# Two residual layers of mixers and gated feed-forward with final RMS norm

A Trainium2 kernel in Tile, and a series of changes to it. Each change is traced through the code, then its result is given.

The kernel keeps the residual `h` and its transposed high/low split `X` in SBUF and passes them through two mixers and two feed-forward layers, ending in a scaled store. Weights stream through `load` and `split`: a DMA fills a `raw` tile, ScalarE rounds it to `whi`, VectorE forms the remainder `wlo`, and TensorE accumulates three products per operand pair in PSUM. In `ffn`, `block` runs four `F` banks on plain products, while the generator `seven` replaces eight products of a group by seven, using operand differences from `combine` and weight sums from `total`. Tiles share slots by tag, and a slot passes on once all accesses to its tile are done. The scheduler derives the semaphore waits between engines and DMAs from the recorded reads and writes of each tile.

## The inputs

The reference program's inputs, by name, type and shape:

~~~text
x: float32 [1, 256, 2048]
ab_norm: float32 [1, 2048]
ab_w_in: float32 [1, 2048, 6160]
ab_conv_qkv: float32 [1, 4, 3072]
ab_a_log: float32 [1, 8]
ab_dt_bias: float32 [1, 8]
ab_out_norm: float32 [1, 128]
ab_lru_conv_w: float32 [1, 4, 1024]
ab_lru_conv_b: float32 [1, 1024]
ab_lru_wa: float32 [1, 8, 128, 128]
ab_lru_ba: float32 [1, 1024]
ab_lru_wx: float32 [1, 8, 128, 128]
ab_lru_bx: float32 [1, 1024]
ab_lru_lambda: float32 [1, 1024]
ab_w_out: float32 [1, 2048, 2048]
cd_norm: float32 [1, 2048]
cd_w_in: float32 [1, 2048, 6152]
cd_f_bias: float32 [1, 8]
cd_w_out: float32 [1, 2048, 2048]
ffn_norm: float32 [2, 2048]
ffn_w_gate: float32 [2, 2048, 5632]
ffn_w_up: float32 [2, 2048, 5632]
ffn_w_down: float32 [2, 5632, 2048]
final_norm: float32 [2048]
~~~

## The kernel

This version passes the check below. Parts that the changes do not touch are left out, as marked.

~~~python
import concourse.bass as bass
from concourse import mybir
from concourse.mybir import dt
F32, F32R, I32 = dt.float32, dt.float32r, dt.int32
AF = mybir.ActivationFunctionType
ALU = mybir.AluOpType
AX = mybir.AxisListType
PSUM = bass.MemoryType.PSUM
D = 2048
T = 256
NK = D // 128
NH = 8
FF = 5632
NJ = FF // 128
NB = FF // 512
EPS = 1e-6
SCALE = 128 ** -0.5
_COLS = [("n0", 16), ("n1", 16), ("n2", 16), ("n3", 16), ("cq", 96), ("cl", 32), ("clb", 8),
         ("lba", 8), ("lbx", 8), ("lam", 8), ("on", 1), ("alog", 8), ("dtb", 8), ("fb", 8)]
COL, _o = {}, 0
for _n, _w in _COLS:
    COL[_n] = (_o, _o + _w)
    _o += _w
NCOL = _o
_TABS = [("ident", 128), ("e16", 16), ("e8", 8), ("ones", 128), ("vm", 128), ("u", 128), ("mz", 128), ("mneg", 128), ("mb", 128),
# ... lines 26 to 30 left out
NTAB = _o
NTAB0 = 152
HB = 8
class Phase:
    def tile(self, *a, **k):
        return self.pool.tile(*a, **k)
def body(tc, A, out):
    nc = tc.nc
    PE, S, V, G = nc.tensor, nc.scalar, nc.vector, nc.gpsimd
    from contextlib import ExitStack
    es = ExitStack()
    pool = lambda name, bufs, **kw: es.enter_context(tc.tile_pool(name=name, bufs=bufs, **kw))
# ... lines 43 to 46 left out
    wl = pool("wl", 3)
    acc = pool("acc", 4, space=PSUM)
    msp = pool("msp", 4, space=PSUM)
    mx, ogp = Phase(), Phase()
    loads, more = [0], []
    def phase(mixer):
        st = ExitStack()
        sub = lambda name, bufs: st.enter_context(tc.tile_pool(name=name, bufs=bufs))
        ogp.pool = sub("og" if mixer else "hid", 3 if mixer else 1)
        mx.pool = sub("mx" if mixer else "fx", 1)
        more[:] = [] if mixer else [1]
        return st
    def ms(shape, name):
        return msp.tile(shape, F32, tag="ms", name=name)
    h = res.tile([128, 2, D], F32, name="h")
    X = res.tile([128, NK, 2, T], F32R, name="X", tag="X")
    tab = cst.tile([128, NTAB], F32, name="tab")
    col = cst.tile([128, NCOL], F32, name="col")
    nc.sync.dma_start(col[:, 0:16], A["col"][:, 0:16])
    with tc.tile_pool(name="warm", bufs=1) as wp:
        wz = wp.tile([128, 256], F32, name="wz")
        V.memset(wz, 0.0)
        S.activation(wz[:, 0:1], wz[:, 1:2], AF.Copy)
        Pz = ms([128, 256], "Pz")
        for _ in range(11):
            PE.matmul(Pz, wz[:, 128:256], wz[:, 0:256], start=True, stop=True)
    tb = {n: tab[:, a:b] for n, (a, b) in TAB.items()}
    cl = {n: col[:, a:b] for n, (a, b) in COL.items()}
    def rsqrt(y, x, tmp):
        V.tensor_scalar(out=tmp.bitcast(I32), in0=x.bitcast(I32), scalar1=1, scalar2=None, op0=ALU.logical_shift_right)
        V.tensor_scalar(out=y.bitcast(I32), in0=tmp.bitcast(I32), scalar1=-1, scalar2=0x5F3759DF,
                        op0=ALU.mult, op1=ALU.add)
        for _ in range(3):
            V.tensor_tensor(out=tmp, in0=y, in1=y, op=ALU.mult)
            V.scalar_tensor_tensor(out=tmp, in0=tmp, scalar=-0.5, in1=x, op0=ALU.mult, op1=ALU.mult)
            V.scalar_tensor_tensor(out=y, in0=tmp, scalar=1.5, in1=y, op0=ALU.add, op1=ALU.mult)
    def log1p_exp_negabs(y, x, n, name):
        u = mx.tile([128, n], F32, name=name + "_u", tag="sm", bufs=12)
        z = mx.tile([128, n], F32, name=name + "_z", tag="sm", bufs=12)
        z2 = mx.tile([128, n], F32, name=name + "_z2", tag="sm", bufs=12)
        V.scalar_tensor_tensor(out=u, in0=x, scalar=-1.0, in1=x, op0=ALU.mult, op1=ALU.min)
        S.activation(u, u, AF.Exp)
        yield
        V.tensor_scalar_add(z, u, 2.0)
        V.reciprocal(z, z)
# ... lines 92 to 100 left out
    def start(gen, pace=2):
        if next(gen, tasks) is not tasks:
            tasks.append([count[0], gen, pace])
    def step(t):
        tasks.remove(t)
        if next(t[1], tasks) is not tasks:
            tasks.append([count[0], *t[1:]])
    def run(gen):
        while True:
            try:
                next(gen)
            except StopIteration as e:
                return e.value
    def need(what):
        while what not in done:
            step(tasks[0])
    def finish():
        while tasks:
            step(tasks[0])
    def tick():
        count[0] += 1
        n = 0
        for t in list(tasks):
            if count[0] - t[0] >= t[2] and n < 2:
                step(t)
                n += 1
    def load(src):
        loads[0] += 1
        if more and loads[0] % 4 == 0:
            raw = mx.tile([128, 1024], F32, name="raw4", tag="raw4", bufs=1)
        else:
            raw = wr.tile([128, 1024], F32, name="raw")
        nc.sync.dma_start(raw, src)
        return raw
    def split(raw):
        hi = wh.tile([128, 1024], F32R, name="whi")
        lo = wl.tile([128, 1024], F32R, name="wlo")
        S.copy(hi, raw)
        V.tensor_sub(lo, raw, hi.bitcast(F32))
        return hi, lo
    def unit(src):
        return split(load(src))
    def wstat(src, wide=False, mid=None):
        n = 2 if wide else 1
        P = acc.tile([128, n, T], F32, name="Pw", tag="acc")
        for u in range(2):
            hi, lo = (t.rearrange("p (k n) -> p k n", n=128) for t in unit(src[u]))
            for kk in range(8):
                k = 8 * u + kk
                if wide:
                    PE.matmul(P.rearrange("p a b -> p (a b)"), hi[:, kk], X[:, k].rearrange("p a b -> p (a b)"),
                              start=k == 0, stop=False)
                else:
                    PE.matmul(P[:, 0], hi[:, kk], X[:, k, 0], start=k == 0, stop=False)
                    PE.matmul(P[:, 0], hi[:, kk], X[:, k, 1], start=False, stop=False)
                PE.matmul(P[:, 0], lo[:, kk], X[:, k, 0], start=False, stop=k == NK - 1)
            if u == 1 and mid:
                mid()
            tick()
        return P if wide else P[:, 0]
    def first(srcs, w):
        xt = ogp.tile([128, NK, T], F32, name="xt", tag="og")
        Ps = [ms([128, T], "Pw") for _ in srcs]
        for q in range(4):
            ks, c = slice(4 * q, 4 * q + 4), slice(q % 2 * 512, q % 2 * 512 + 512)
            nc.sync.dma_start(xt[:, ks], A["xt"][:, ks])
            if q % 2 == 0:
                ws = [(wr.tile([128, 1024], F32, name="raw"), wh.tile([128, 1024], F32R, name="whi"),
                       wl.tile([128, 1024], F32R, name="wlo")) for _ in srcs]
# ... lines 170 to 174 left out
            for k in range(4 * q, 4 * q + 4):
                S.activation(X[:, k, 0], xt[:, k], AF.Copy, scale=w[:, k:k + 1])
                V.scalar_tensor_tensor(out=X[:, k, 1], in0=xt[:, k], scalar=w[:, k:k + 1], in1=X[:, k, 0].bitcast(F32),
                                       op0=ALU.mult, op1=ALU.subtract)
# ... lines 179 to 187 left out
    def scaled(P, name, scale=1.0, tag="t1", bufs=5):
        a = mx.tile([128, T], F32, name=name, tag=tag, bufs=bufs)
        S.copy(a, P[:, 1])
        V.tensor_tensor(out=a, in0=P[:, 0], in1=a, op=ALU.add)
        if scale == 1.0:
            V.tensor_tensor(out=a, in0=a, in1=nrm["rb"], op=ALU.mult)
        else:
            V.scalar_tensor_tensor(out=a, in0=a, scalar=scale, in1=nrm["rb"], op0=ALU.mult, op1=ALU.mult)
        return a
    def xstat(xk, srcs, tail=0):
        Ps = [acc.tile([128, 512], F32, name=f"Px{t}", tag="acc") for t in range(2)]
        n = len(srcs) * 2
        held = []
        for u, src in enumerate(srcs):
# ... lines 202 to 205 left out
            elif u < len(srcs) - 1:
                continue
            else:
                todo = [(*x, (t,)) for t in range(2) for x in held]
            for u1, (hi, lo), tt in todo:
                for kk in range(2):
                    k = 2 * u1 + kk
                    x = xk(k)
                    for t in tt:
                        ts = slice(t * 128, (t + 1) * 128)
                        PE.matmul(Ps[t], x[:, 0, ts], hi[:, kk], start=k == 0, stop=False)
                        PE.matmul(Ps[t], x[:, 0, ts], lo[:, kk], start=False, stop=False)
                        PE.matmul(Ps[t], x[:, 1, ts], hi[:, kk], start=False, stop=k == n - 1)
            tick()
        return Ps
    ssp = res.tile([128, 2, 4], F32, name="ssp")
    nrm = {}
    def sumsq(g, *ts):
        for t in ts or range(2):
            j = mx.tile([128, 512], F32, name="junk", tag="t2", bufs=2 if more else 4)
            S.activation(j, h[:, t, g * 512:(g + 1) * 512], AF.Square, accum_out=ssp[:, t, g:g + 1])
    def to_x(g, w, late=False):
        if late:
            yield
        for kt in range(4 * g, 4 * g + 4):
            P = ms([128, T], "Pt")
            for t in range(2):
                PE.transpose(P[:, t * 128:(t + 1) * 128], h[:, t, kt * 128:(kt + 1) * 128], tb["ident"])
            S.activation(X[:, kt, 0], P, AF.Copy, scale=w[:, kt:kt + 1])
            V.scalar_tensor_tensor(out=X[:, kt, 1], in0=P, scalar=w[:, kt:kt + 1], in1=X[:, kt, 0].bitcast(F32),
                                   op0=ALU.mult, op1=ALU.subtract)
    def rstd():
        x = mx.tile([128, 2], F32, name="rx", tag="sm", bufs=12)
        tmp = mx.tile([128, 2], F32, name="rt", tag="sm", bufs=12)
        rs = res.tile([128, 2], F32, name="rs", tag="rs", bufs=2)
        V.tensor_reduce(out=x, in_=ssp, axis=AX.X, op=ALU.add)
        V.tensor_scalar(out=x, in0=x, scalar1=1.0 / D, scalar2=EPS, op0=ALU.mult, op1=ALU.add)
        rsqrt(rs, x, tmp)
        nrm["rs"] = rs
    def rstd_rows():
        rs = nrm["rs"]
        dg = mx.tile([128, 2, 128], F32, name="dg", tag="t1", bufs=5)
        P = ms([128, 2, 128], "Prb")
        for t in range(2):
            V.tensor_scalar_mul(dg[:, t], tb["ident"], rs[:, t:t + 1])
            PE.matmul(P[:, t], tb["ones"], dg[:, t], start=True, stop=True)
        rb = res.tile([128, T], F32, name="rb", tag="rb", bufs=1)
        S.copy(rb, P.rearrange("p a b -> p (a b)"))
        nrm["rb"] = rb
    def out_proj(xk, srcs4, then=None, tail=0):
        for g in range(4):
            Ps = xstat(xk, srcs4(g), tail if g == 3 else 0)
            for t in range(2):
                hs = h[:, t, g * 512:(g + 1) * 512]
                V.tensor_tensor(out=hs, in0=Ps[t], in1=hs, op=ALU.add)
            if then:
                then(g)
    def norm_then(w):
        def f(g):
            sumsq(g)
            start(to_x(g, w, late=True))
            if g == 3:
                finish()
        return f
    def total(a, b, name):
        t = mx.tile([128, 1024], F32, name=name, tag="T", bufs=3)
        V.tensor_tensor(out=t, in0=a, in1=b, op=ALU.add)
        hi = mx.tile([128, 1024], F32R, name="thi", tag="thi", bufs=2)
        lo = mx.tile([128, 1024], F32R, name="tlo", tag="tlo", bufs=2)
        S.copy(hi, t)
        V.tensor_sub(lo, t, hi.bitcast(F32))
        return t, (hi, lo)
    def combine(x4):
        f = mx.tile([128, 4, T], F32, name="cf", tag="T", bufs=3)
        c = mx.tile([128, 4, 2, 128], F32, name="cc4", tag="T", bufs=3)
        r = mx.tile([128, 2, 4, 2, 128], F32R, name="comb", tag="comb", bufs=3)
        V.tensor_tensor(out=f, in0=x4[:, :, 0].bitcast(F32), in1=x4[:, :, 1].bitcast(F32), op=ALU.add)
        a11, a21, a12, a22 = (f[:, 2 * j:2 * j + 2, t * 128:(t + 1) * 128] for j in range(2) for t in range(2))
        for i, (x, y) in enumerate(((a21, a22), (a21, a11), (a22, c[:, 1]), (a12, c[:, 2]))):
            V.tensor_tensor(out=c[:, i], in0=x, in1=y, op=ALU.subtract)
        S.copy(r[:, 0], c)
        V.tensor_tensor(out=r[:, 1], in0=c, in1=r[:, 0].bitcast(F32), op=ALU.subtract)
        return r
    class Bank:
        def __init__(self, t, n):
            self.t, self.n, self.i = t, n, 0
        def add(self, A, B):
            hi, lo = (t.rearrange("p (k n) -> p k n", n=512) for t in B)
            for kk in range(2):
                xh, xl = A(kk)
                PE.matmul(self.t, xh, hi[:, kk], start=self.i == kk == 0, stop=False)
                PE.matmul(self.t, xh, lo[:, kk], start=False, stop=False)
                PE.matmul(self.t, xl, hi[:, kk], start=False, stop=kk == 1 and self.i == self.n - 1)
            self.i += 1
    def block(src, x, comb, nd, hooks, tail=0):
        plain = [(i, u) for m in range(nd) if m not in comb for u in (2 * m, 2 * m + 1) for i in range(2)]
        n, ns = len(plain) // 2, len(comb)
        F = [[Bank(acc.tile([128, 512], F32, name=f"F{t}{i}", tag="acc"), n + (ns if t * i == 0 else 0)) for i in range(2)]
             for t in range(2)]
        M = [Bank(ms([128, 512], f"M{j}"), ns) for j in range(4)]
        def xs(k, t):
            return [x(k)[:, j, t * 128:(t + 1) * 128] for j in range(2)]
        def seven(m):
            c = comb[m]()
            cx = lambda i: lambda kk: [c[:, j, i, kk] for j in range(2)]
            q = lambda j, t: lambda kk: xs(4 * m + 2 * j + kk, t)
            b11 = load(src(0, 2 * m))
            M[0].add(q(0, 0), split(b11))
            yield
            b12 = load(src(1, 2 * m))
            t, w = total(b11, b12, "T1")
            M[1].add(cx(0), w)
            yield
            b22 = load(src(1, 2 * m + 1))
            F[0][1].add(cx(3), split(b22))
            yield
            M[3].add(cx(1), total(b12, b22, "T3")[1])
            yield
            t, w = total(t, b22, "T2")
            M[2].add(cx(2), w)
            yield
            b21 = load(src(0, 2 * m + 1))
            F[0][0].add(q(1, 0), split(b21))
            yield
            F[1][0].add(q(1, 1), total(t, b21, "T4")[1])
            yield
        def ends():
            c1, v, w5, w7 = (mx.tile([128, 512], F32, name=f"e{i}", tag=f"e{i}", bufs=1) for i in range(4))
            S.copy(c1, M[0].t)
            for o, a, b, op in ((v, M[2], c1, ALU.subtract), (w5, M[1], v, ALU.add), (v, M[3], v, ALU.add), (w7, M[3], w5, ALU.add)):
                V.tensor_tensor(out=o, in0=a.t, in1=b, op=op)
            return [[c1, w5], [v, w7]]
        two = [seven(m) for m in comb]
        sevens = [two[i] for i in ((0,) * 7 if ns == 1 else (0,) * 7 + (1,) * 7)]
        lead, trail = 2, 3 if ns == 1 and nd > 3 else 2
        gaps = max(len(plain) - lead - trail, 1)
        held, e, k = [], None, 0
        for j, (i, u) in enumerate(plain):
            if j in hooks:
                hooks[j]()
            w = unit(src(i, u))
            held.append((i, u, w))
            if j < len(plain) - tail:
                todo, held = [(*held[0], (0, 1))], []
            elif j < len(plain) - 1:
                continue
            else:
                todo = [(*y, (t,)) for t in range(2) for y in held]
            for i1, u1, w1, tt in todo:
                for t in tt:
                    F[t][i1].add(lambda kk: xs(2 * u1 + kk, t), w1)
            tick()
            while k < len(sevens) and k < (j - lead + 2) * len(sevens) // gaps:
                next(sevens[k])
                k += 1
                if k == len(sevens):
                    e = ends()
        return [[y.t for y in f] for f in F], e
    def ffn(L, then, fin=None):
        gu, dn = A[f"gu{L}"], A[f"dn{L}"]
        todo, cx, ch = [], {}, {}
        def turn():
            hid, j, t, a = todo.pop(0)
            P = ms([128, 4, 128], "Ph")
            for i in range(4):
                PE.transpose(P[:, i], a[:, i * 128:(i + 1) * 128], tb["ident"])
            d = hid[:, 4 * j:4 * j + 4, :, t * 128:(t + 1) * 128]
            S.copy(d[:, :, 0], P)
            V.tensor_tensor(out=d[:, :, 1], in0=P, in1=d[:, :, 0].bitcast(F32), op=ALU.subtract)
        b = 0
        for piece in (4, 4, 3):
            hid = ogp.tile([128, 16, 2, T], F32R, name="hid", tag="hid")
            for j in range(piece):
                hooks = {2: turn, 3: turn} if todo else {}
                if b == 0:
                    hooks[1] = lambda: cx.update({0: combine(X[:, 0:4])})
                    hooks[8] = rstd
                if j == 1:
                    hooks[5] = lambda: ch.update({0: combine(hid[:, 0:4])})
                if b == 1:
                    hooks[0] = lambda: cx.update({1: combine(X[:, 4:8])})
                F, e = block(lambda i, u: gu[b, u, i], lambda k: X[:, k], {m: lambda m=m: cx[m] for m in range(1 + b % 2)}, 4, hooks)
                a = [mx.tile([128, 512], F32, name=f"fa{t}", tag="fa", bufs=2) for t in range(2)]
                for t in range(2):
                    r = nrm["rs"][:, t:t + 1]
                    V.tensor_tensor(out=a[t], in0=F[t][0], in1=e[t][0], op=(ALU.add, ALU.subtract)[t])
                    S.activation(a[t], a[t], AF.Silu, scale=r)
                for t in range(2):
                    r = nrm["rs"][:, t:t + 1]
                    V.tensor_tensor(out=e[t][1], in0=F[t][1], in1=e[t][1], op=ALU.add)
                    V.scalar_tensor_tensor(out=a[t], in0=e[t][1], scalar=r, in1=a[t], op0=ALU.mult, op1=ALU.mult)
                    todo.append((hid, j, t, a[t]))
                b += 1
            u0 = 2 * (b - piece)
            for p in range(2):
                end = b == NB and p == 1
                F, e = block(lambda i, u: dn[2 * p + i, u0 + u], lambda k: hid[:, k], {0: lambda: ch[0]}, piece,
                             {2: turn, 3: turn} if todo else {}, 3 if end and fin else 0)
                hs = [[h[:, t, (2 * p + i) * 512:(2 * p + i + 1) * 512] for i in range(2)] for t in range(2)]
                for t in range(2):
                    for i in range(2):
                        V.tensor_tensor(out=e[t][i], in0=hs[t][i], in1=e[t][i], op=ALU.subtract if t > i else ALU.add)
                for t in range(2):
                    for i in range(2):
                        V.tensor_tensor(out=hs[t][i], in0=F[t][i], in1=e[t][i], op=ALU.add)
                    if end and fin:
                        fin(t)
                if b == NB and not (end and fin):
                    then(2 * p)
                    then(2 * p + 1)
    def small_proj(src, n):
        raw = mx.tile([128, NK, n], F32, name="sraw", tag="t1", bufs=5)
        nc.sync.dma_start(raw, src)
        w = mx.tile([128, NK, 2, n], F32R, name="sw2", tag="t2", bufs=4)
        S.copy(w[:, :, 0], raw)
        V.tensor_sub(w[:, :, 1], raw, w[:, :, 0].bitcast(F32))
        P = ms([2 * n, 2 * T], "Ps")
# ... lines 423 to 425 left out
        sp = mx.tile([2 * n, 2, T], F32, name="sp", tag="t2", bufs=4)
        S.copy(sp.rearrange("p a b -> p (a b)"), P)
        yield
        Q = ms([128, 2, n], "Psq")
# ... lines 430 to 433 left out
        o = mx.tile([128, 2, n], F32, name="so", tag="so", bufs=1)
# ... lines 435 to 437 left out
    def conv(P, w, bias=None):
        x = mx.tile([128, T], F32, name="cx", tag="cx", bufs=1)
        V.tensor_tensor(out=x, in0=P, in1=nrm["rb"], op=ALU.mult)
        c = mx.tile([128, T], F32, name="cv", tag="cv", bufs=4)
        if bias is None:
            S.activation(c, x, AF.Copy, scale=w[:, 3:4])
        else:
            S.activation(c, x, AF.Identity, scale=w[:, 3:4], bias=bias)
        for i in range(1, 4):
            V.scalar_tensor_tensor(out=c[:, i:], in0=x[:, 0:T - i], scalar=w[:, 3 - i:4 - i], in1=c[:, i:],
                                   op0=ALU.mult, op1=ALU.add)
        return c
    def mixer0():
        W = A["w0w"]
        beta = mx.tile([128, 2, NH], F32, name="beta")
        gg = mx.tile([128, 2, NH], F32, name="gg")
        eG = mx.tile([128, 2, 2, NH], F32, name="eG")
        neG = mx.tile([128, NH], F32, name="neG")
        def gates():
# ... lines 457 to 459 left out
            ea = mx.tile([128, NH], F32, name="ea")
            S.activation(ea, cl["alog"], AF.Exp)
            xa = mx.tile([128, 2, NH], F32, name="xa", tag="sm", bufs=12)
# ... lines 463 to 477 left out
        c8 = mx.tile([128, 8], F32, name="c8")
        def lru_rate():
            nl = mx.tile([128, 16], F32, name="nl", tag="nl", bufs=1)[:, 0:8]
            V.tensor_scalar_mul(nl, cl["lam"], -1.0)
            yield from log1p_exp_negabs(c8, nl, 8, "sl")
            V.scalar_tensor_tensor(out=c8, in0=nl, scalar=0.0, in1=c8, op0=ALU.max, op1=ALU.add)
            V.tensor_scalar_mul(c8, c8, 8.0)
            done.add("rate")
        lsc = []
        HS = mx.tile([128, 8, T], F32, name="HS", tag="hs", bufs=1)
        def lru_tile(n, P, lw):
            R, XI = lsc[0][:, 0], lsc[0][:, 1]
            xc = conv(P, cl["cl"][:, 4 * n:4 * n + 4], cl["clb"][:, n:n + 1])
            yield
            Pg = ms([128, 2, T], "Pgate")
            PE.matmul(Pg[:, 0], lw[:, 0], xc, start=True, stop=True)
            PE.matmul(Pg[:, 1], lw[:, 1], xc, start=True, stop=True)
            S.activation(R[:, n], Pg[:, 0], AF.Sigmoid, bias=cl["lba"][:, n:n + 1])
            S.activation(XI[:, n], Pg[:, 1], AF.Sigmoid, bias=cl["lbx"][:, n:n + 1])
            V.tensor_scalar_mul(R[:, n], R[:, n], c8[:, n:n + 1])
            V.tensor_tensor(out=XI[:, n], in0=XI[:, n], in1=xc, op=ALU.mult)
            done.add(f"lru{n}")
        def lru_scan():
# ... lines 501 to 503 left out
            R, XI = lsc[0][:, 0], lsc[0][:, 1]
# ... lines 505 to 511 left out
            for n in range(0, 10, 2):
                if n < 8:
                    a2 = mx.tile([128, 2, T], F32, name="a2", tag="t2", bufs=4)
# ... lines 515 to 532 left out
        def head_conv(hd, i, P, dst):
            c = conv(P, cl["cq"][:, 4 * (8 * i + hd):4 * (8 * i + hd) + 4])
            if dst is None:
                S.activation(c, c, AF.Silu)
                return c
            for ch in range(2):
                S.activation(dst[ch], c[:, ch * 128:(ch + 1) * 128], AF.Silu)
        def head_task(hd, qk, c):
# ... lines 541 to 543 left out
            sq = mx.tile([128, 2, 2, 128], F32, name="sq", tag="t2", bufs=4)
            vg = mx.tile([128, 2, 128], F32, name="vg", tag="t1", bufs=5)
# ... lines 546 to 556 left out
            dec = mx.tile([128, 2, 128], F32, name="dec", tag="t1", bufs=5)
            S.activation(dec, Pd, AF.Exp)
            V.tensor_tensor(out=dec, in0=dec, in1=tb["u"].unsqueeze(1).to_broadcast([128, 2, 128]), op=ALU.mult)
            x = mx.tile([128, 2, 2], F32, name="ssx", tag="sm", bufs=12)
            tmp = mx.tile([128, 2, 2], F32, name="sst", tag="sm", bufs=12)
            r = mx.tile([128, 2, 2], F32, name="ssr", tag="sm", bufs=12)
            V.tensor_scalar_add(x, Pss, EPS)
            rsqrt(r, x, tmp)
            if hh == 0:
                cols[gr] = mx.tile([128, 4, 2, 4], F32, name="cc", tag="cc", bufs=2)
# ... lines 567 to 573 left out
            vt = mx.tile([128, 2, 128], F32, name="vt", tag="vt", bufs=HB)
            kt = mx.tile([128, 128], F32, name="kt", tag="kt", bufs=HB)
# ... lines 576 to 579 left out
            for ch in range(2):
                S.activation(vt[:, ch], Pv[:, ch], AF.Copy, scale=cc[:, 2, ch:ch + 1])
            S.activation(kt, Pv[:, 2], AF.Copy, scale=cc[:, 3, 0:1])
            heads[hd] = (qk[1], vt, kt)
            if hh == 0:
                mats[gr] = ogp.tile([128, 4, 8, 128], F32, name="gsc", tag="og")
# ... lines 586 to 598 left out
        def group_task(gr):
# ... lines 600 to 604 left out
            Xi = mx.tile([128, 8, 32], F32, name="Xi", tag="xi", bufs=1)
            Vc = mx.tile([128, 8, 32], F32, name="Vc", tag="t1", bufs=5)
            L = mx.tile([128, 8, 16], F32, name="L16", tag="l16", bufs=3)
            Xs = mx.tile([128, 8, 16], F32, name="X16", tag="l16", bufs=3)
            tmp = mx.tile([128, 8, 16], F32, name="tmp16", tag="l16", bufs=3)
            def to_px():
                for q in range(4):
                    s = slice(32 * q, 32 * q + 32)
                    V.transpose(out=Px[s, :, s], in_=Xi[s])
# ... lines 614 to 620 left out
            for l in range(1, 15):
# ... lines 622 to 625 left out
                V.tensor_tensor(out=Xs[:, :, 0:n], in0=Xs[:, :, 0:n], in1=tmp[:, :, 0:n], op=ALU.subtract)
                if l % 2 == 0 and l < 14:
                    yield
            for i in range(2):
# ... lines 630 to 638 left out
            V1 = mx.tile([128, 8, 32], F32, name="V1", tag="t1", bufs=5)
# ... lines 640 to 649 left out
            V1 = mx.tile([128, 8, 32], F32, name="V3", tag="t1", bufs=5)
# ... lines 651 to 665 left out
            for ch in range(2):
                z = [heads[hd][1][:, ch] for hd in hds]
                yield
                if ch == 1:
                    zt = mx.tile([128, 4, 128], F32, name="zv", tag="t2", bufs=4)
# ... lines 671 to 681 left out
                y = mx.tile([128, 4, 128], F32, name="y", tag="t2", bufs=4)
# ... lines 683 to 685 left out
                c1 = mx.tile([128, 4, 128], F32, name="c1", tag="t2", bufs=4)
# ... lines 687 to 695 left out
                if ch == 0:
                    PS = ms([128, 4, 128], "PS")
                    for hh, hd in enumerate(hds):
                        PE.matmul(PS[:, hh], heads[hd][2], y[:, hh], start=True, stop=True)
                    Sst = mx.tile([128, 4, 128], F32, name="Sst", tag="Sst", bufs=1)
# ... lines 701 to 704 left out
                o = mx.tile([128, 4, 128], F32, name="orw", tag="orw", bufs=2)
# ... lines 706 to 717 left out
            so = mx.tile([128, 2, 4], F32, name="sso", tag="sm", bufs=12)
            for ch, o in enumerate(outs):
                for hh in range(4):
                    j = mx.tile([128, 128], F32, name="junk2", tag="t2", bufs=4)
                    S.activation(j, o[:, hh], AF.Square, accum_out=so[:, ch, hh:hh + 1])
            yield
            r2 = mx.tile([128, 2, 4], F32, name="rq4b", tag="sm", bufs=12)
            r3 = mx.tile([128, 2, 4], F32, name="rq4c", tag="sm", bufs=12)
# ... lines 726 to 735 left out
            if gr == 0:
                mats["O"] = ogp.tile([128, 8, 2, T], F32R, name="Od", tag="og")
            yield
            for ch, o in enumerate(outs):
                PT = ms([128, 4, 128], "PT")
                for hh in range(4):
                    PE.transpose(PT[:, hh], o[:, hh], tb["ident"])
                d = mats["O"][:, 4 * gr:4 * gr + 4, :, ch * 128:(ch + 1) * 128]
                S.activation(d[:, :, 0], PT, AF.Copy, scale=cl["on"][:, 0:1])
                V.scalar_tensor_tensor(out=d[:, :, 1], in0=PT, scalar=cl["on"][:, 0:1], in1=d[:, :, 0].bitcast(F32),
                                       op0=ALU.mult, op1=ALU.subtract)
            done.add(f"group{gr}")
        def zproj(zg):
            Ps = xstat(lambda k: X[:, k], [A["w0x"][zg, u] for u in range(8)])
            if zg == 1:
                need("group0")
            zsil = mx.tile([128, 2, 512], F32, name="zsil", tag="zs", bufs=1)
            for t in range(2):
                S.activation(zsil[:, t], Ps[t], AF.Silu, scale=nrm["rs"][:, t:t + 1])
            zs[zg] = zsil
        waiting, qks = [], []
        def convs(n):
            for hd, which, P in [waiting.pop(0) for _ in waiting[:n]]:
                c = head_conv(hd, (1, 0, 2)[which], P, [q[:, which] for q in qks[hd]] if which < 2 else None)
                if which == 2:
                    start(head_task(hd, qks[hd], c))
        def ready():
            rstd_rows()
            start(gates())
        for hd in range(NH):
            qks.append([mx.tile([128, 2, 128], F32, name=f"qk{ch}", tag=f"qk{ch}", bufs=(4, HB)[ch]) for ch in range(2)])
# ... lines 767 to 769 left out
            for which in range(3):
                early = hd == 1 and which < 2
                waiting.append((hd, which, wstat(W[16 + 3 * hd + which], mid=ready if early and which else None)))
                if early and which == 0:
                    for g in range(4):
                        nc.sync.dma_start(h[:, :, g * 512:(g + 1) * 512], A["x"][:, :, g * 512:(g + 1) * 512])
# ... lines 776 to 785 left out
        lsc.append(ogp.tile([128, 2, 8, T], F32, name="lsc", tag="og"))
        for n in range(8):
            lw = mx.tile([128, 2, 128], F32, name="lw", tag="t1", bufs=5)
# ... lines 789 to 793 left out
        Ol = ogp.tile([128, 8, 2, T], F32R, name="Ol", tag="og")
# ... lines 795 to 801 left out
        wo = A["wo0"]
        out_proj(lambda k: Ol[:, k], lambda g: [wo[g, 4 + u] for u in range(4)])
        finish()
        Od = mats["O"]
        out_proj(lambda k: Od[:, k], lambda g: [wo[g, u] for u in range(4)], norm_then(cl["n1"]))
    def mixer1():
        W = A["w1w"]
        lf = mx.tile([128, 2, NH], F32, name="lf")
        nf = mx.tile([8, 2, T], F32R, name="nf", tag="Sst", bufs=1)
        def forget():
            ff = yield from small_proj(A["w1s"], 8)
            xf = mx.tile([128, 2, NH], F32, name="xf", tag="nl", bufs=1)
# ... lines 814 to 822 left out
            PE.matmul(Pf[:, 1], lf[:, 1], tb["u"], start=False, stop=True)
            S.activation(nf[:, 0], Pf.rearrange("p a b -> p (a b)"), AF.Copy, scale=-1.0)
            V.scalar_tensor_tensor(out=nf[:, 1], in0=Pf.rearrange("p a b -> p (a b)"), scalar=-1.0,
                                   in1=nf[:, 0].bitcast(F32), op0=ALU.mult, op1=ALU.subtract)
            done.add("forget")
        rope = mx.tile([32, 2, T], F32, name="rope", tag="zs", bufs=1)
        nc.sync.dma_start(rope, A["rope"])
        vv = ogp.tile([128, 2, 2, 1024], F32, name="vv", tag="og")
        Of = ogp.tile([128, 8, 2, T], F32R, name="Of", tag="og")
        Om = ogp.tile([128, 8, 2, T], F32R, name="Om", tag="og")
        def values(i):
            for g in range(2):
                Ps = xstat(lambda k: X[:, k], [A["w1x"][2 * i + g, u] for u in range(8)])
                if i == g == 0:
                    rstd()
                    start(forget())
                for t in range(2):
                    V.tensor_scalar_mul(vv[:, i, t, g * 512:(g + 1) * 512], Ps[t], nrm["rs"][:, t:t + 1])
        def attend(i, hd, q, k, O):
            if i == 0:
                sel = mx.tile([8, 128], F32R, name="sel", tag="kt", bufs=HB)
# ... lines 844 to 852 left out
            p = mx.tile([128, 3, 128], F32, name="pr", tag="t2", bufs=4)
            m = mx.tile([128, 2], F32, name="mxx", tag="sm", bufs=12)
            s = mx.tile([128, 2], F32, name="sxx", tag="sm", bufs=12)
# ... lines 856 to 867 left out
            PT = ms([128, 3, 128], "PpT")
            for b in range(3):
                PE.transpose(PT[:, b], p[:, b], tb["ident"])
            pt = mx.tile([128, 3, 128], F32, name="pt", tag="t2", bufs=4)
# ... lines 872 to 880 left out
        def qk_head(i, hd):
            r = []
            for which in range(2):
                t = scaled(wstat(W[16 * i + 2 * hd + which], True), "qkt", SCALE if which == 0 else 1.0, "vt", HB)
                if i == 1:
                    sw = mx.tile([32, T], F32, name="sw", tag="t1", bufs=5)
                    V.stream_shuffle(sw, t[0:32], rot)
                    V.tensor_tensor(out=sw, in0=sw, in1=rope[:, 1], op=ALU.mult)
                    V.tensor_tensor(out=t[0:32], in0=t[0:32], in1=rope[:, 0], op=ALU.mult)
                    V.tensor_tensor(out=t[0:32], in0=t[0:32], in1=sw, op=ALU.add)
                r.append(t)
            return r
# ... lines 893 to 900 left out
        wo = A["wo1"]
        out_proj(lambda k: Of[:, k], lambda g: [wo[g, u] for u in range(4)])
        finish()
        out_proj(lambda k: Om[:, k], lambda g: [wo[g, 4 + u] for u in range(4)], norm_then(cl["n3"]))
    with phase(True):
        mixer0()
    with phase(False):
        ffn(0, norm_then(cl["n2"]))
    with phase(True):
        mixer1()
    cs = [slice(i * 512, (i + 1) * 512) for i in range(4)]
    fo = []
    def first_half(g):
        if g == 0:
            fo.append(res.tile([128, 3, D], F32, name="fin", tag="X"))
            nc.sync.dma_start(fo[0][:, 2], A["fw"].to_broadcast([128, D]))
        sumsq(g)
        for t in range(2):
            V.tensor_tensor(out=fo[0][:, t, cs[g]], in0=h[:, t, cs[g]], in1=fo[0][:, 2, cs[g]], op=ALU.mult)
        if g == 1:
            V.tensor_reduce(out=part, in_=ssp[:, :, 0:2], axis=AX.X, op=ALU.add)
            V.tensor_scalar(out=part, in0=part, scalar1=1.0 / D, scalar2=EPS, op0=ALU.mult, op1=ALU.add)
            S.activation(pre, part, AF.Sqrt)
    def second_half(t):
# ... lines 925 to 936 left out
        a, b, c = (slice(0, 512), slice(512, 1280), slice(1280, D))
        S.activation(o[:, a], o[:, a], AF.Copy, scale=y)
        for q in (b, c):
            V.tensor_scalar_mul(o[:, q], o[:, q], y)
        for q, eng in ((b, nc.sync), (a, nc.scalar), (c, nc.sync)):
            eng.dma_start(out[:, t, q], o[:, q])
    part, pre, xf, yf, zf = (res.tile([128, 2], F32, name=f"fin{i}") for i in range(5))
    with phase(False):
        ffn(1, first_half, second_half)
    es.close()
def layout(inputs):
    import numpy as np
    I = {k: np.asarray(v) for k, v in inputs.items()}
    f = np.float32
    ca = np.ascontiguousarray
    def wtiles(w, cols):
        return ca(np.stack([w[:, c:c + 128].reshape(-1, 128, 128).reshape(2, 8, 128, 128).transpose(0, 2, 1, 3).reshape(2, 128, -1)
                            for c in cols]))
    def xgroups(w, cols):
        return ca(np.stack([w[:, c:c + 512].reshape(-1, 2, 128, 512).transpose(0, 2, 1, 3).reshape(-1, 128, 1024)
                            for c in cols]))
# ... lines 958 to 975 left out
    for L, n in ((0, "ab_w_out"), (1, "cd_w_out")):
        r[f"wo{L}"] = xgroups(I[n][0], [512 * g for g in range(4)])
        gw, uw, dw = I["ffn_w_gate"][L], I["ffn_w_up"][L], I["ffn_w_down"][L]
        r[f"gu{L}"] = ca(np.stack([xgroups(w, [512 * b for b in range(NB)]) for w in (gw, uw)], 2))
        r[f"dn{L}"] = xgroups(dw, [512 * g for g in range(4)])
    r["lruw"] = ca(np.stack([I["ab_lru_wa"][0], I["ab_lru_wx"][0]]).transpose(1, 2, 0, 3))
    r["fw"] = I["final_norm"].reshape(1, D)
    feat = lambda v: v.reshape(-1, 128).T
    rep = lambda v: np.repeat(v.reshape(1, -1), 128, 0)
    taps = lambda w: w.reshape(4, -1, 128).transpose(2, 1, 0).reshape(128, -1)
    parts = dict(n0=feat(I["ab_norm"][0]), n1=feat(I["ffn_norm"][0]), n2=feat(I["cd_norm"][0]), n3=feat(I["ffn_norm"][1]),
                 cq=taps(I["ab_conv_qkv"][0]), cl=taps(I["ab_lru_conv_w"][0]), clb=feat(I["ab_lru_conv_b"][0]),
# ... lines 988 to 1008 left out
def kernel(**inputs):
    import numpy as np
    import concourse.bacc as _bacc
    import concourse.tile as _tile
    from concourse.bass_utils import run_bass_kernel_spmd as _run
    nc = _bacc.Bacc("TRN2", target_bir_lowering=False, num_devices=1)
    arrays = layout(inputs)
    A = {n: nc.dram_tensor(f"in_{n}", a.shape, dt.from_np(a.dtype), kind="ExternalInput").ap() for n, a in arrays.items()}
    out = nc.dram_tensor("out_h", (128, 2, D), F32, kind="ExternalOutput").ap()
    with _tile.TileContext(nc) as tc:
        body(tc, A, out)
    r = _run(nc, [{f"in_{n}": a for n, a in arrays.items()}], core_ids=[0])
    return np.ascontiguousarray(r.results[0]["out_h"].transpose(1, 0, 2).reshape(1, T, D))
~~~

## The check

Each version is built for the chip and then run in the instruction-level simulator with its race detector on. The run must end, and the outputs must be finite and agree with the reference within bounds. A version can fail by a data race (a PSUM bank conflict among them), a semaphore race, a deadlock, NaN or inf, wrong values, a read of memory that it has not written, or a refusal by the build. The simulator fills memory that was never written with NaN and refuses most reads of bytes that still belong to an earlier tile. Tile gives a tile its slot at its first write; tiles of one tag take their slots in the order in which the code first writes them, while other ready work may be reordered; a deadlock over slots is found when the kernel is built.

## Change 1, to the kernel above

This one passes the check and is taken as given; a later change starts from it.

~~~diff
--- before.py
+++ after.py
@@ -222,7 +222,7 @@
     nrm = {}
     def sumsq(g, *ts):
         for t in ts or range(2):
-            j = mx.tile([128, 512], F32, name="junk", tag="t2", bufs=2 if more else 4)
+            j = mx.tile([128, 512], F32, name="junk", tag="t2", bufs=4)
             S.activation(j, h[:, t, g * 512:(g + 1) * 512], AF.Square, accum_out=ssp[:, t, g:g + 1])
     def to_x(g, w, late=False):
         if late:
@@ -276,9 +276,9 @@
         V.tensor_sub(lo, t, hi.bitcast(F32))
         return t, (hi, lo)
     def combine(x4):
-        f = mx.tile([128, 4, T], F32, name="cf", tag="T", bufs=3)
-        c = mx.tile([128, 4, 2, 128], F32, name="cc4", tag="T", bufs=3)
-        r = mx.tile([128, 2, 4, 2, 128], F32R, name="comb", tag="comb", bufs=3)
+        f = mx.tile([128, 4, T], F32, name="cf", tag="cf", bufs=1)
+        c = mx.tile([128, 4, 2, 128], F32, name="cc4", tag="cc4", bufs=1)
+        r = mx.tile([128, 2, 4, 2, 128], F32R, name="comb", tag="comb", bufs=2)
         V.tensor_tensor(out=f, in0=x4[:, :, 0].bitcast(F32), in1=x4[:, :, 1].bitcast(F32), op=ALU.add)
         a11, a21, a12, a22 = (f[:, 2 * j:2 * j + 2, t * 128:(t + 1) * 128] for j in range(2) for t in range(2))
         for i, (x, y) in enumerate(((a21, a22), (a21, a11), (a22, c[:, 1]), (a12, c[:, 2]))):
@@ -335,9 +335,8 @@
             for o, a, b, op in ((v, M[2], c1, ALU.subtract), (w5, M[1], v, ALU.add), (v, M[3], v, ALU.add), (w7, M[3], w5, ALU.add)):
                 V.tensor_tensor(out=o, in0=a.t, in1=b, op=op)
             return [[c1, w5], [v, w7]]
-        two = [seven(m) for m in comb]
-        sevens = [two[i] for i in ((0,) * 7 if ns == 1 else (0,) * 7 + (1,) * 7)]
-        lead, trail = 2, 3 if ns == 1 and nd > 3 else 2
+        sevens = [s for m in comb for s in [seven(m)] for _ in range(7)]
+        lead, trail = 2, 3 if nd > 3 else 2
         gaps = max(len(plain) - lead - trail, 1)
         held, e, k = [], None, 0
         for j, (i, u) in enumerate(plain):
@@ -382,10 +381,8 @@
                     hooks[8] = rstd
                 if j == 1:
                     hooks[5] = lambda: ch.update({0: combine(hid[:, 0:4])})
-                if b == 1:
-                    hooks[0] = lambda: cx.update({1: combine(X[:, 4:8])})
-                F, e = block(lambda i, u: gu[b, u, i], lambda k: X[:, k], {m: lambda m=m: cx[m] for m in range(1 + b % 2)}, 4, hooks)
-                a = [mx.tile([128, 512], F32, name=f"fa{t}", tag="fa", bufs=2) for t in range(2)]
+                F, e = block(lambda i, u: gu[b, u, i], lambda k: X[:, k], {0: lambda: cx[0]}, 4, hooks)
+                a = [mx.tile([128, 512], F32, name=f"fa{t}", tag="fa", bufs=4) for t in range(2)]
                 for t in range(2):
                     r = nrm["rs"][:, t:t + 1]
                     V.tensor_tensor(out=a[t], in0=F[t][0], in1=e[t][0], op=(ALU.add, ALU.subtract)[t])
~~~

## Change 2, on top of change 1

~~~diff
--- before.py
+++ after.py
@@ -63,13 +63,12 @@
     tab = cst.tile([128, NTAB], F32, name="tab")
     col = cst.tile([128, NCOL], F32, name="col")
     nc.sync.dma_start(col[:, 0:16], A["col"][:, 0:16])
-    with tc.tile_pool(name="warm", bufs=1) as wp:
-        wz = wp.tile([128, 256], F32, name="wz")
-        V.memset(wz, 0.0)
-        S.activation(wz[:, 0:1], wz[:, 1:2], AF.Copy)
-        Pz = ms([128, 256], "Pz")
-        for _ in range(11):
-            PE.matmul(Pz, wz[:, 128:256], wz[:, 0:256], start=True, stop=True)
+    wz = h[:, 0, 0:256]
+    V.memset(wz, 0.0)
+    S.activation(wz[:, 0:1], wz[:, 1:2], AF.Copy)
+    Pz = ms([128, 256], "Pz")
+    for _ in range(6):
+        PE.matmul(Pz, wz[:, 128:256], wz[:, 0:256], start=True, stop=True)
     tb = {n: tab[:, a:b] for n, (a, b) in TAB.items()}
     cl = {n: col[:, a:b] for n, (a, b) in COL.items()}
     def rsqrt(y, x, tmp):
~~~

The change drops the `warm` pool, zeroes `h[:, 0, 0:256]` as the warm-up operand instead, and issues six matmuls rather than eleven. Two things are to be checked: whether the `A["x"]` load into `h` waits for the warm-up matmuls that read `wz`, and whether every element of `h` that the warm-up wrote is replaced before the first residual add reads it.

The six matmuls read `wz[:, 128:256]` and `wz[:, 0:256]`, both views of `h`, after the memset has filled all 256 columns. The later `nc.sync.dma_start(h[:, :, g * 512:(g + 1) * 512], ...)` with `g` 0 overwrites those bytes, so the scheduler records a write-after-read edge from the matmuls to it. The Trainium skill's page "TensorE: Matmul & The Clock Gate" states that matmuls complete in program order, so a wait that covers the sixth covers all six. Memset, activation and matmuls need no loaded data, so the load's wait ends.

The four loads take 512 columns each for both rows of `h`, 4 × 512 = 2048 = `D`. Columns 0 to 255 of row 0, all that the memset and the activation wrote, lie inside the first. In `out_proj`, `V.tensor_tensor(out=hs, in0=Ps[t], in1=hs, op=ALU.add)` reads slice `g` after the load that wrote it, and that wait is for the DMA's full completion count. The residual sum starts from `A["x"]` in every element.

Verdict: it passes the check.

Result: the version passed the check.

## Change 3, to the kernel above

~~~diff
--- before.py
+++ after.py
@@ -276,9 +276,9 @@
         V.tensor_sub(lo, t, hi.bitcast(F32))
         return t, (hi, lo)
     def combine(x4):
-        f = mx.tile([128, 4, T], F32, name="cf", tag="T", bufs=3)
-        c = mx.tile([128, 4, 2, 128], F32, name="cc4", tag="T", bufs=3)
-        r = mx.tile([128, 2, 4, 2, 128], F32R, name="comb", tag="comb", bufs=3)
+        f = mx.tile([128, 4, T], F32, name="cf", tag="cf", bufs=1)
+        c = mx.tile([128, 4, 2, 128], F32, name="cc4", tag="cc4", bufs=1)
+        r = mx.tile([128, 2, 4, 2, 128], F32R, name="comb", tag="comb", bufs=2)
         V.tensor_tensor(out=f, in0=x4[:, :, 0].bitcast(F32), in1=x4[:, :, 1].bitcast(F32), op=ALU.add)
         a11, a21, a12, a22 = (f[:, 2 * j:2 * j + 2, t * 128:(t + 1) * 128] for j in range(2) for t in range(2))
         for i, (x, y) in enumerate(((a21, a22), (a21, a11), (a22, c[:, 1]), (a12, c[:, 2]))):
~~~

The change moves `cf` and `cc4` in `combine` from tag `T` to single-slot tags of their own and cuts `comb` from three slots to two. Two things are to be checked: whether each `cf` and `cc4` is released before the next `combine` writes its successor, and whether two `comb` slots cover `cx[0]`, `cx[1]` and `ch[0]` over the span in which each is still read.

Inside `combine`, `cf` is read only by the four subtractions that fill `cc4`, and `cc4` only by those subtractions, `S.copy(r[:, 0], c)` and the subtraction into `r[:, 1]`. Neither is kept after its call, so each single slot passes on once the call has a slot for `r`.

`comb` is kept longer. `cx[0]` is written at hook 1 of `b == 0` and read in all gate/up blocks up to `b` 10. `cx[1]` is written at hook 0 of `b == 1` and read in odd blocks up to `b` 9. Hook 5 of that same block writes the third, `ch[0]`: two slots, both held.

`ch[0]` needs `cx[1]` to end, which needs `M[1].add(cx(0), w)` in block 9. That bank is an `ms` tile, first written in code order behind `M[1]` of the first down block, which follows block 3. That `M[1]` reads `ch[0]`. So `ch[0]` waits for block 9, block 9 for the down block, and the down block for `ch[0]`; `cx[0]`, needed until block 10, is further behind. No slot is ever freed.

Verdict: it deadlocks.

Result: the version deadlocked.

~~~text
DeadlockException: Deadlock detected!
Tile fin_19984 (needed by I-19985, InstDMACopy from kernel.py::916) is waiting for a slot of tag 'X' of pool 'res' (bufs=1); all of that tag's slots are held by X_77.
Tile comb_5799 (needed by I-5805, InstTensorCopy from kernel.py::286) is waiting for a slot of tag 'comb' (without tag= or offset=, a tile's tag is its name) of pool 'fx' (bufs=2); all of that tag's slots are held by comb_5167, comb_5504.
Tile thi_6753 (needed by I-6755, InstTensorCopy from kernel.py::275) is waiting for a slot of tag 'thi' (without tag= or offset=, a tile's tag is its name) of pool 'fx' (bufs=2); all of that tag's slots are held by thi_6656, thi_6723.
[cut]
~~~

## Change 4, to the kernel above

~~~diff
--- before.py
+++ after.py
@@ -382,10 +382,8 @@
                     hooks[8] = rstd
                 if j == 1:
                     hooks[5] = lambda: ch.update({0: combine(hid[:, 0:4])})
-                if b == 1:
-                    hooks[0] = lambda: cx.update({1: combine(X[:, 4:8])})
-                F, e = block(lambda i, u: gu[b, u, i], lambda k: X[:, k], {m: lambda m=m: cx[m] for m in range(1 + b % 2)}, 4, hooks)
-                a = [mx.tile([128, 512], F32, name=f"fa{t}", tag="fa", bufs=2) for t in range(2)]
+                F, e = block(lambda i, u: gu[b, u, i], lambda k: X[:, k], {0: lambda: cx[0]}, 4, hooks)
+                a = [mx.tile([128, 512], F32, name=f"fa{t}", tag="fa", bufs=4) for t in range(2)]
                 for t in range(2):
                     r = nrm["rs"][:, t:t + 1]
                     V.tensor_tensor(out=a[t], in0=F[t][0], in1=e[t][0], op=(ALU.add, ALU.subtract)[t])
~~~

The change makes every gate/up block use only the combination `cx[0]`, dropping `cx[1]`, and raises `fa` from two slots to four. Two things are to be checked: whether the three `T` slots suffice when `combine(hid[:, 0:4])` at hook 5 writes `cf` and `cc4` among the `total` tiles of `seven`, and whether the `fx` pool fits in SBUF with the larger `fa`.

With one group, `plain` has 12 entries and `gaps` is 7, so step s of `seven` runs after entry s + 1. Hook 5 falls between the `T3` and `T2` steps, and tag `T` is first written in the order `T1`, `T3`, `cf`, `cc4`, `T2`, `T4`. `T1` stays until `T2` reads it. `T3` ends with its own `thi` and `tlo`, which need nothing from `combine`; its slot serves `cc4`. The subtractions into `cc4` end `cf`, whose slot serves `T2`; `T2` ends `T1`, whose slot serves `T4`. Every wait points to earlier work, and three slots suffice. `F[1][1]` takes 6 adds and the other banks 7, so no product is lost.

`fa` grows by 2 × 2048 bytes per partition. The printed tags of `fx` come to 78,208 bytes, with `hid` 110,976. Over the same outer pools the mixer phase already places three `og` slots, 49,152 bytes, and in `mixer0` tags with tiles of 512 bytes or more totalling 64,000: 113,152. The larger `fx` fits.

Verdict: it passes the check.

Result: the version passed the check.
